# A change to a kernel

A Trainium2 kernel in Tile for eight cores. Each change is traced through the code before it is run; then its result is given, and at the end why.

## The inputs

From the reference program:

~~~python
D_MODEL = 1024
BATCH = 1
SEQ = 512
DEPTH = 2
CHUNK = 64
Q_BLOCK = 128
N_A_LAYERS = DEPTH // 2
N_B_LAYERS = DEPTH - N_A_LAYERS
CONV_WIDTH = 31
D_FF = 4 * D_MODEL
N_HEADS = 8
QK_NOPE_DIM = 128
QK_ROPE_DIM = 64
QK_HEAD_DIM = QK_NOPE_DIM + QK_ROPE_DIM
V_HEAD_DIM = 128
Q_LORA_RANK = 384
KV_LORA_RANK = 256
ROPE_BASE = 10000.0
RMS_EPS = 1e-6
LN_EPS = 1e-5
kernel_name = "yoco_conformer_conv_mla_hybrid"
_drawn_inputs = setup_float32
def setup_float32(seed: int = 0) -> dict:
    key = jax.random.key(0)
    ks = jax.random.split(key, 40)
    f32 = jnp.float32
    def nrm(k, shape, fan_in):
        return jax.random.normal(k, shape, f32) * (fan_in ** -0.5)
    def gain(k, shape):
        return 1.0 + 0.1 * jax.random.normal(k, shape, f32)
    def bias(k, shape):
        return 0.02 * jax.random.normal(k, shape, f32)
    D = D_MODEL
    return {
        "x": jax.random.normal(ks[0], (BATCH, SEQ, D), f32),
        "mix_pre_g": gain(ks[1], (DEPTH, D)),
        "mix_post_g": gain(ks[2], (DEPTH, D)),
        "ffn_pre_g": gain(ks[3], (DEPTH, D)),
        "ffn_post_g": gain(ks[4], (DEPTH, D)),
        "w_ff1": nrm(ks[5], (DEPTH, D, D_FF), D),
        "w_ff2": nrm(ks[6], (DEPTH, D_FF, D), D_FF),
        "conv_w_pw1": nrm(ks[7], (N_A_LAYERS, D, 2 * D), D),
        "conv_b_pw1": bias(ks[8], (N_A_LAYERS, 2 * D)),
        "conv_w_dw": nrm(ks[9], (N_A_LAYERS, CONV_WIDTH, D), CONV_WIDTH),
        "conv_b_dw": bias(ks[10], (N_A_LAYERS, D)),
        "conv_ln_g": gain(ks[11], (N_A_LAYERS, D)),
        "conv_ln_b": bias(ks[12], (N_A_LAYERS, D)),
        "conv_w_pw2": nrm(ks[13], (N_A_LAYERS, D, D), D),
        "conv_b_pw2": bias(ks[14], (N_A_LAYERS, D)),
        "mla_w_dq": nrm(ks[15], (N_B_LAYERS, D, Q_LORA_RANK), D),
        "mla_q_norm_g": gain(ks[16], (N_B_LAYERS, Q_LORA_RANK)),
        "mla_w_uq": nrm(ks[17], (N_B_LAYERS, Q_LORA_RANK, N_HEADS * QK_HEAD_DIM), Q_LORA_RANK),
        "mla_w_o": nrm(ks[18], (N_B_LAYERS, N_HEADS * V_HEAD_DIM, D), N_HEADS * V_HEAD_DIM),
        "kv_in_g": gain(ks[19], (D,)),
        "kv_w_dkv": nrm(ks[20], (D, KV_LORA_RANK), D),
        "kv_norm_g": gain(ks[21], (KV_LORA_RANK,)),
        "kv_w_kr": nrm(ks[22], (D, QK_ROPE_DIM), D),
        "kv_w_uk": nrm(ks[23], (KV_LORA_RANK, N_HEADS * QK_NOPE_DIM), KV_LORA_RANK),
        "kv_w_uv": nrm(ks[24], (KV_LORA_RANK, N_HEADS * V_HEAD_DIM), KV_LORA_RANK),
    }
def setup_float32(seed=0):
    import zlib
    import numpy as np
    out = dict(_drawn_inputs(seed))
    spreads = {}
    factors = {'conv_b_pw1': 2.948, 'conv_ln_b': 2.856, 'mla_q_norm_g': 3.893}
    for name, (base, spread) in spreads.items():
        noise = np.random.default_rng([zlib.crc32(name.encode()), seed]).standard_normal(out[name].shape)
        drawn = base * np.exp(spread * noise) if base else spread * noise
        out[name] = __import__('jax').numpy.asarray(drawn.astype(out[name].dtype))
    for name, factor in factors.items():
        out[name] = (out[name] * factor).astype(out[name].dtype)
    return out
def setup_inputs():
    return {k: jnp.asarray(v).astype(jnp.bfloat16) for k, v in setup_float32(0).items()}
~~~

## The kernel

This version passes the check below. Parts that the changes do not touch are left out, as marked.

~~~python
import numpy as np
import ml_dtypes
from concourse import mybir, bass
from concourse.libnrt import PhysicalAddress, get_dma_mask_from_physical, logical_to_physical_core_id
BF = mybir.dt.bfloat16
F32 = mybir.dt.float32
AF = mybir.ActivationFunctionType
OP = mybir.AluOpType
GRP = [list(range(8))]
ALL8 = ("core_a", "core_b", "hbm")
NARM = 128
RMS_EPS = 1e-6
LN_EPS = 1e-5
def input_shard_spec():
    return {
        "w_ff1": (None, None, "hbm"),
        "w_ff2": (None, "hbm", None),
        "conv_w_dw": (None, None, ALL8),
        "conv_b_dw": (None, ALL8),
        "mla_w_uq": (None, None, "hbm"),
        "mla_w_o": (None, "hbm", None),
        "kv_w_uk": (None, "hbm"),
        "kv_w_uv": (None, "hbm"),
    }
def peers(arm):
    base = arm.logical - arm.logical % 8
    rank = arm.logical % 8
    node = arm.node_id_4
    out = []
    for r in range(8):
        ph = logical_to_physical_core_id(base + r, node, trn_type="TRN2")
        pa = PhysicalAddress.from_phys(ph, node_id=node)
        out.append((r, ph, pa.rid, pa.pnc, get_dma_mask_from_physical(arm.pa.phys, ph)))
    return rank, out
def eight(m):
    bits = [e for e in range(16) if m >> e & 1]
    return sum(1 << e for e in bits[-8:])
C_C, C_S, C_SEL, C_CT, C_ST, C_MR, C_QI = 0, 64, 128, 192, 320, 448, 960
C_PM = 1088
C_W = 1090
def core_tables():
# ... lines 42 to 44 left out
    C = np.concatenate([cos, cos], 1)
    S = np.concatenate([-sin, sin], 1)
# ... lines 47 to 66 left out
def kernel(tc, ins, outs):
    nc = tc.nc
    V, A, G, T = nc.vector, nc.scalar, nc.gpsimd, nc.tensor
# ... lines 70 to 72 left out
    with tc.manual_schedule(), tc.sbuf_pool(name="sb", bufs=1) as pool, tc.sbuf_pool(name="wts", bufs=4) as wp, \
            tc.psum_pool(name="ps", bufs=8) as pp:
        def bank():
            return pp.tile([128, 512], F32, name="bk", tag="bk")
        def tbank():
            return pp.tile([128, 8, 128], BF, name="bk", tag="bk")
        def t8():
            return pool.tile([128, 4096], BF, name="t8", tag="t8", bufs=2)[:]
        def small(name, w=1):
            return pool.tile([128, w], F32, name=name)
        ex_u = pool.tile([128, 8, 128], BF, name="ex_u")
        ex_f = [[pool.tile([128, (768, 256)[h]], BF, name=f"ex_f{l}{h}") for h in range(2)] for l in range(2)]
        ex_o = [pool.tile([128, (768, 256)[h]], BF, name=f"ex_o{h}") for h in range(2)]
        ex_l = pool.tile([128, 3, 8, 64], BF, name="ex_l")
        ex_h = [pool.tile([128, 3, 512], BF, name=f"ex_h{h}") for h in range(2)]
        scr_w = pool.tile([128, 512], BF, name="scr_w")
# ... lines 89 to 91 left out
        def warm(n, w=512, b=None):
            wb = bank() if b is None else b
            for _ in range(n):
                T.matmul(wb[:, 0:w], scr_w[:, 0:128], scr_w[:, 0:w], start=True, stop=True)
        warm(8)
        shared = [ex_u[:], ex_l[:], ex_h[0][:], ex_h[1][:]] + [t[:] for l in ex_f for t in l] + [t[:] for t in ex_o]
        chain, held = [], []
        def after(i, f):
            tc.add_manual_dep(i.ins, f.ins.name,
                              mybir.DependencyInfo(mybir.DependencyClass.Sync, mybir.DependencyReason.DATA), reason="order")
        def hold(f):
            held.append(f)
        def load(dst, src, depth=4):
            i = nc.sync.dma_start(out=dst, in_=src)
            while held:
                after(i, held.pop())
            if len(chain) >= depth:
                tc.add_manual_dep(i.ins, chain[-depth].name,
                                  mybir.DependencyInfo(mybir.DependencyClass.Sync, mybir.DependencyReason.DATA),
                                  reason="queue depth")
            chain.append(i.ins)
        def tiny(dst, src):
            nc.sync.dma_start(out=dst, in_=src)
        ident = pool.tile([128, 128], BF, name="ident")
        xt = t8().rearrange("p (t d) -> p t d", t=4)
        RA_MP = 0
        R_MP, R_FP, R_KV, R_LG, R_LB, R_QN, R_KN = 0, 8, 24, 32, 40, 48, 51
        vecsA = pool.tile([8, 128], BF, name="vecsA")
        vecs1 = pool.tile([3, 128], BF, name="vecs1")
        vecsT = pool.tile([31, 128], BF, name="vecsT")
        vecsB = pool.tile([53, 128], BF, name="vecsB")
        nc.sync.dma_start(out=xt[:, 0, :], in_=x[0, 0:128, :])
        A.dma_start(out=vecsA[:], in_=ins["mix_pre_g"][0].rearrange("(k c) -> k c", c=128))
        A.dma_start(out=ident[:], in_=ident_d[:, :])
        A.dma_start(out=vecsT[:], in_=ins["conv_w_dw"][0])
# ... lines 127 to 130 left out
        G.dma_start(out=vecs1[0:2, :],
                    in_=ins["conv_b_pw1"][0].rearrange("(s c) -> s c", s=2)[:, bass.ds(gpid * 128, 128)])
        wpw1 = pool.tile([128, 2048], BF, name="t4", tag="t4", bufs=1)[:].rearrange("p (k c) -> p k c", k=8)
# ... lines 134 to 136 left out
        tab = pool.tile([128, C_W], BF, name="tab")
        x_own = pool.tile([128, 1024], BF, name="x_own")
        bpw2 = pool.tile([1, 1024], BF, name="bpw2")
        wpw2 = [wp.tile([128, 4, 1024], BF, name="w2", tag="w2") for _ in range(2)]
# ... lines 141 to 147 left out
        gbr = pool.tile([128, 1024], BF, name="gbr")
# ... lines 149 to 155 left out
        def load_gb(name, src):
            gb[name] = pool.tile([128, 1024], BF, name="gb", tag="gb", bufs=2)
            load(gb[name][:], src.partition_broadcast(128))
        load_gb("mpost0", ins["mix_post_g"][0])
        w1c, w2c = [[], []], [[], []]
        def load_w1(l, c, k0=0, k1=8):
            if k0 == 0:
                w1c[l].append(wp.tile([128, 8, 512], BF, name="w1", tag="w1"))
            w = w1c[l][c]
            src = ins["w_ff1"][l, :, c * 512:(c + 1) * 512].rearrange("(k p) c -> p k c", p=128)
            for k in range(k0, k1, 2):
                load(w[:, k:k + 2, :], src[:, k:k + 2, :])
        def load_w2(l, c, k0=0, k1=4):
            if k0 == 0:
                w2c[l].append(wp.tile([128, 4, 1024], BF, name="w2", tag="w2"))
            src = ins["w_ff2"][l, c * 512:(c + 1) * 512, :].rearrange("(k p) c -> p k c", p=128)
            for k in range(k0, k1):
                load(w2c[l][c][:, k, :], src[:, k, :])
        load_w1(0, 0)
        with tc.collective(replica_groups=GRP, shared_outs=shared, sems=10) as cc:
            def pair_send(sends):
                for arm in tc.SwitchCoreId([mybir.EngineType.Pool], n=NARM):
                    rank, ps = peers(arm)
                    r, ph, rid, pnc, m = ps[rank ^ 1]
                    for dst, src, sem in sends:
                        cc.remote_dma(dst[:], src[:], remote_sem=sem, pid=pnc, routing_id=rid, dma_engine_mask=m)
                for dst, src, sem in sends:
                    cc.wait_inc(sem, 16, acquire=[dst[:]])
            tsw = small("tsw", 2)
            V.memset(tsw[:], 1.0)
            def act_set(f):
                A.activation(tsw[:, 0:1], tsw[:, 1:2], f)
            mh = small("mh")
            V.memset(mh[:], -0.5)
            ones = pool.tile([128, 128], BF, name="ones")
            V.memset(ones[:], 1.0)
            onesD = pool.tile([128, 128], BF, name="onesD")
            V.memset(onesD[:, 0:64], 1.0 / 1024)
            V.memset(onesD[:, 64:128], -1.0 / 1024)
            up = pool.tile([128, 544], BF, name="up")
            V.memset(up[:, 0:32], 0.0)
            scr = pool.tile([128, 1024], BF, name="scr")
            scr2 = pool.tile([128, 1024], BF, name="scr2")
            def rsq(dst, src, scale, eps, w=1):
                tmp = pool.tile([128, w], F32, name="rsqt", tag="rsqt", bufs=4)
                V.tensor_scalar(tmp[:], src, scale, eps, OP.mult, OP.add)
                G.tensor_tensor(dst, tmp[:], mh[:], OP.pow)
            ident32 = pool.tile([128, 32], BF, name="ident32")
# ... lines 204 to 211 left out
            tapb = pool.tile([128, 31], BF, name="tapb")
            diag = pool.tile([128, 31, 32], BF, name="diag")
# ... lines 214 to 217 left out
            us = pool.tile([128, 8, 128], BF, name="us")
            crs = [pool.tile([128, 512], BF, name=f"crs{r}") for r in range(4)]
            xb = {}
            def xtrans(t):
                bs = xb[t] = [tbank()] if t < 3 else [tbank(), tbank()]
                for k in (range(8) if t < 3 else (4, 5, 6, 7, 0, 1, 2, 3)):
                    T.transpose(bs[k // 4 % len(bs)][:, k, :], xt[:, t, k * 128:(k + 1) * 128], ident[:])
            def gain_evac(t, k0, k1, b):
                V.tensor_tensor(xT[:, k0:k1, t * 128:(t + 1) * 128], b[:, k0:k1, :],
                                vA[:, RA_MP + k0:RA_MP + k1].unsqueeze(2).broadcast_to([128, k1 - k0, 128]), OP.mult)
            def xsq(t):
                A.activation(scr[:], xt[:, t, :], AF.Square, accum_out=ssq[:, t:t + 1])
            def xrs(t):
                rsq(rs[:, t:t + 1], ssq[:, t:t + 1], 1.0 / 1024, RMS_EPS)
            rdg = pool.tile([128, 4, 128], BF, name="rdg")
            def rdiag(t):
                V.tensor_scalar(rdg[:, t, :], ident[:], rs[:, t:t + 1], None, OP.mult)
            Rb = pool.tile([128, 512], F32, name="Rb")
            def rrow(hf):
                b = bank()
                for t in (2 * hf, 2 * hf + 1):
                    T.matmul(b[:, (t % 2) * 128:(t % 2 + 1) * 128], ones[:], rdg[:, t, :], start=True, stop=True)
                A.activation(Rb[:, hf * 256:hf * 256 + 256], b[:, 0:256], AF.Copy)
            pb1 = {}
            def pw1(hf, s):
                b = pb1[hf, s] = bank()
                for k in range(8):
                    T.matmul(b[:, 0:256], wpw1[:, k, s * 128:(s + 1) * 128], xT[:, k, hf * 256:hf * 256 + 256],
                             start=(k == 0), stop=(k == 7))
            ths = {}
            def glu_gate(hf):
                th = ths[hf] = pool.tile([128, 256], F32, name="th", tag="th", bufs=2)
                V.tensor_tensor(th[:], pb1[hf, 1][:, 0:256], Rb[:, hf * 256:hf * 256 + 256], OP.mult)
            def glu_sig(hf):
                A.activation(ths[hf][:], ths[hf][:], AF.Tanh, bias=bgH[:], scale=0.5)
                A.activation(ths[hf][:], ths[hf][:], AF.Copy, bias=0.5, scale=0.5)
            ats = {}
            def glu_out(hf, step):
                if step == 0:
                    ats[hf] = pool.tile([128, 256], F32, name="at", tag="at", bufs=2)
                    V.tensor_tensor(ats[hf][:], pb1[hf, 0][:, 0:256], Rb[:, hf * 256:hf * 256 + 256], OP.mult)
                else:
                    V.scalar_tensor_tensor(up[:, 30 + hf * 256:286 + hf * 256], ats[hf][:], v1[:, 0:1], ths[hf][:],
                                           OP.add, OP.mult)
            cr = []
            def conv():
                cr.extend(bank() for _ in range(4))
                for q in range(8):
                    for c in range(4):
                        j = q * 4 + c
                        if j > 30:
                            continue
                        for r in range(4):
                            T.matmul(cr[r][32 * c:32 * c + 32, :], diag[32 * r:32 * r + 32, j, :],
                                     up[32 * r:32 * r + 32, j:j + 512], start=(q == 0), stop=(j + 4 > 30),
                                     skip_group_check=True, tile_position=(32 * r, 32 * c))
            def conv_evac():
                for r in range(4):
                    if r % 2 == 0:
                        V.tensor_copy(crs[r][:], cr[r][:])
                    else:
                        A.activation(crs[r][:], cr[r][:], AF.Copy)
# ... lines 280 to 350 left out
            dgg = pool.tile([128, 8, 128], BF, name="dgg")
# ... lines 352 to 362 left out
            qrT = [pool.tile([128, 2, 128], BF, name=f"qrT{i}") for i in range(2)]
            latr = [pool.tile([128, 512], BF, name=f"latr{i}") for i in range(2)]
# ... lines 365 to 371 left out
            mr2 = pool.tile([128, 2], BF, name="mr2")
            mrow = pool.tile([128, 128], BF, name="mrow")
# ... lines 374 to 378 left out
            warm(6)
            cc.wait_inc(cc.sems[0], 16, acquire=[ex_u[:]])
            ub = ex_u
            sq = pool.tile([128, 8, 128], BF, name="sq")
# ... lines 383 to 395 left out
            dgl = pool.tile([128, 128], BF, name="dg", tag="dg", bufs=2)
# ... lines 397 to 403 left out
            rln = pool.tile([128, 128], BF, name="rln")
            V.tensor_copy(rln[:], rl_p[:, 0:128])
            warm(2)
            yn = pool.tile([128, 8, 128], BF, name="yn")
            sl = pool.tile([128, 8, 128], BF, name="sl")
            tn = pool.tile([128, 8, 128], BF, name="tn")
# ... lines 410 to 431 left out
            wdq = pool.tile([128, 8, 384], BF, name="wdq")
            wuq = pool.tile([128, 3, 768], BF, name="wuq")
            wuv = pool.tile([128, 2, 512], BF, name="wuv")
            tw = t8()
            wkv = tw[:, 0:2560].rearrange("p (k c) -> p k c", k=8)
            wuk = tw[:, 2560:3584].rearrange("p (k c) -> p k c", k=2)
            load_w2(0, 2)
            load(wkv[:, :, 0:256], ins["kv_w_dkv"][:, :].rearrange("(k p) c -> p k c", p=128))
            load(wkv[:, :, 256:320], ins["kv_w_kr"][:, :].rearrange("(k p) c -> p k c", p=128))
            load_w2(0, 3)
            dsrc = ins["mla_w_dq"][0].rearrange("(k p) c -> p k c", p=128)
            for k in (4, 6, 0, 2):
                load(wdq[:, k:k + 2], dsrc[:, k:k + 2])
            usrc = ins["mla_w_uq"][0].rearrange("(k p) c -> p k c", p=128)
            load(wuk[:], ins["kv_w_uk"][:, :].rearrange("(k p) c -> p k c", p=128))
            load_gb("fpost0", ins["ffn_post_g"][0])
            wo = t8().rearrange("p (k c) -> p k c", k=4)
            osrc = ins["mla_w_o"][0].rearrange("(k p) c -> p k c", p=128)
            wq4 = wuq[:].rearrange("p k (h c) -> p k h c", h=4)
            uqr = pool.tile([128, 3, 4, 64], BF, name="uqr")
            uqs = pool.tile([128, 3, 4, 64], BF, name="uqs")
            ukT = pool.tile([128, 4, 256], BF, name="ukT")
            class Post:
                def __init__(self, name, m, h_in, g, e2):
                    self.name, self.m, self.h_in, self.g, self.e2 = name, m, h_in, g, e2
                    self.st = small(name + "s", 8)
                    self.mg = pool.tile([128, 1024], BF, name="mg", tag="mg", bufs=2)
                    self.hT = None
                def square(self, i):
                    b, c0, w = self.m[i]
                    A.activation(scr[:, c0:c0 + w], b, AF.Square, accum_out=self.st[:, i:i + 1])
                def gain(self, i):
                    b, c0, w = self.m[i]
                    V.tensor_tensor(self.mg[:, c0:c0 + w], b, gb[self.g][:, c0:c0 + w], OP.mult)
                def acc(self, i):
                    st = self.st
                    V.tensor_scalar(st[:, 4 + i:5 + i], st[:, i:i + 1], 1.0 / 1024, self.e2 if i == 0 else st[:, 3 + i:4 + i],
                                    OP.mult, OP.add)
                def early(self):
                    self.square(0)
                    self.gain(1)
                    self.square(1)
                    self.acc(0)
                    self.gain(0)
                    self.acc(1)
                def last(self):
                    i, st = len(self.m) - 1, self.st
                    self.square(i)
                    A.activation(st[:, 3:4], st[:, i:i + 1], AF.Sqrt, bias=st[:, 3 + i:4 + i], scale=1.0 / 1024)
                    self.gain(i)
                    V.reciprocal(st[:, 7:8], st[:, 3:4])
                def base(self):
                    self.hT = [bank(), bank()]
                    for k in range(8):
                        T.matmul(self.hT[k // 4][:, (k % 4) * 128:(k % 4 + 1) * 128], self.h_in[:, k * 128:(k + 1) * 128], ident[:],
                                 start=(k % 4 == 0), stop=False, skip_group_check=True)
                def trans(self):
                    dg = pool.tile([128, 128], BF, name="dg", tag="dg", bufs=2)
                    V.tensor_scalar(dg[:], ident[:], self.st[:, 7:8], None, OP.mult)
                    for k in (4, 5, 6, 7, 0, 1, 2, 3):
                        T.matmul(self.hT[k // 4][:, (k % 4) * 128:(k % 4 + 1) * 128], self.mg[:, k * 128:(k + 1) * 128], dg[:],
                                 start=False, stop=True, skip_group_check=True)
                def evac(self, name, row, engs):
                    hT = pool.tile([128, 8, 128], BF, name="hT", tag="hT", bufs=2)
                    if row is not None:
                        def vg(k0, k1):
                            q = self.hT[k0 // 4][:].rearrange("p (k c) -> p k c", k=4)
                            V.tensor_tensor(hT[:, k0:k1, :], q[:, k0 % 4:k0 % 4 + k1 - k0, :],
                                            vT[:, row + k0:row + k1].unsqueeze(2).broadcast_to([128, k1 - k0, 128]), OP.mult)
                        def ag(k):
                            A.activation(hT[:, k, :], self.hT[k // 4][:, (k % 4) * 128:(k % 4 + 1) * 128], AF.Copy,
                                         scale=vT[:, row + k:row + k + 1])
                        ag(4)
                        vg(6, 8)
                        ag(5)
                        vg(0, 3)
                        ag(3)
                        return hT
                    for i in range(2):
                        o_ = hT[:, i * 4:i * 4 + 4, :].rearrange("p k c -> p (k c)")
                        if engs[i] == "V":
                            V.tensor_copy(o_, self.hT[i][:])
                        else:
                            A.activation(o_, self.hT[i][:], AF.Copy)
                    return hT
                def new_h(self, hs=(0, 1)):
                    if 0 in hs:
                        self.h = pool.tile([128, 1024], BF, name="hn", tag="hn", bufs=3)
                    hn = self.h
                    for h in hs:
                        ss = slice(h * 512, h * 512 + 512)
                        V.scalar_tensor_tensor(hn[:, ss], self.mg[:, ss], self.st[:, 7:8], self.h_in[:, ss], OP.mult, OP.add)
                    return hn
                def base_last(self):
                    self.hb = bank()
                    T.matmul(self.hb[:], ident[:], self.h_in[:, 512:1024], start=True, stop=False, skip_group_check=True)
                def new_h_last(self):
                    hn = pool.tile([128, 1024], BF, name="hn", tag="hn", bufs=3)
                    dg = pool.tile([128, 128], BF, name="dg", tag="dg", bufs=2)
                    V.tensor_scalar(dg[:], ident[:], self.st[:, 7:8], None, OP.mult)
                    T.matmul(self.hb[:], dg[:], self.mg[:, 512:1024], start=False, stop=True, skip_group_check=True)
                    V.scalar_tensor_tensor(hn[:, 0:512], self.mg[:, 0:512], self.st[:, 7:8], self.h_in[:, 0:512], OP.mult, OP.add)
                    A.activation(hn[:, 512:1024], self.hb[:], AF.Copy)
                    return hn
                def stat(self, name):
                    st = small(name, 3)
                    for h in range(2):
                        A.activation(scr[:, h * 512:h * 512 + 512], self.h[:, h * 512:h * 512 + 512], AF.Square,
                                     accum_out=st[:, (0, 2)[h]:(1, 3)[h]])
                    V.tensor_scalar(st[:, 1:2], st[:, 0:1], 1.0 / 1024, RMS_EPS, OP.mult, OP.add)
                    V.tensor_scalar(st[:, 1:2], st[:, 2:3], 1.0 / 1024, st[:, 1:2], OP.mult, OP.add)
                    return st
            def evac_out(ps, engs):
                sb = pool.tile([128, sum(w for _, w in ps)], BF, name=f"sb{len(ps)}", tag=f"sb{len(ps)}", bufs=2)
                o = 0
                for (b, w), e in zip(ps, engs):
                    if e == "V":
                        f = V.tensor_copy(sb[:, o:o + w], b)
                    else:
                        f = A.activation(sb[:, o:o + w], b, AF.Copy)
                    o += w
                return sb, f
            def pair_add(ps, ex):
                o = 0
                for b, w in ps:
                    T.matmul(b, ident[:], ex[:, o:o + w], start=False, stop=True, skip_group_check=True)
                    o += w
            def out_banks():
                bs = [bank(), bank(), bank()]
                pa = [(bs[0][:], 512), (bs[1][:, 0:256], 256)]
                pb = [(bs[2][:, 0:256], 256)]
                return pa, pb, [(bs[0][:], 0, 512), (bs[1][:, 0:256], 512, 256), (bs[2][:, 0:256], 768, 256)]
            def ffn(l, P0, hT, sems):
# ... lines 565 to 568 left out
                r = pool.tile([128, 16, 128], BF, name="r", tag="r")
                for c in range(4):
                    b = bank()
                    KF = (4, 6, 7, 5, 0, 1, 2, 3)
# ... lines 573 to 576 left out
                    for k, jj in seq:
                        T.matmul(b[:, jj * 128:(jj + 1) * 128], w1c[l][c][:, k, jj * 128:(jj + 1) * 128], hT[:, k, :],
                                 start=(k == 4 and (c > 0 or jj == 0)), stop=(k == 3), skip_group_check=(c == 0))
                    rr = pool.tile([128, 512], F32, name="rr", tag="rr", bufs=2)
                    A.activation(rr[:], b[:], AF.Relu)
                    V.tensor_tensor(r[:, c * 4:c * 4 + 4, :].rearrange("p k c -> p (k c)"), rr[:], rr[:], OP.mult)
                pa, pb, pieces = out_banks()
                P1 = Post(f"pf{l}", pieces, h, f"fpost{l}", e2[:])
                for j in range(16):
                    T.matmul(pa[0][0], r[:, j, :], w2c[l][j // 4][:, j % 4, 0:512], start=(j == 0), stop=(j == 15))
                    T.matmul(pa[1][0], r[:, j, :], w2c[l][j // 4][:, j % 4, 512:768], start=(j == 0), stop=(j == 15))
                if l == 0:
                    for k in range(8):
                        V.tensor_scalar(wkv[:, k, :], wkv[:, k, :], vT[:, R_KV + k:R_KV + k + 1], None, OP.mult)
                    for k in (4, 5, 6, 7, 0, 1, 2, 3):
                        (V if k >= 4 else G).tensor_scalar(wdq[:, k, :], wdq[:, k, :], vT[:, R_MP + k:R_MP + k + 1], None, OP.mult)
                sa, _ = evac_out(pa, "VA")
                if l == 0:
                    for k in range(2):
                        V.tensor_scalar(wuk[:, k, :], wuk[:, k, :], vT[:, R_KN + k:R_KN + k + 1], None, OP.mult)
                for j in range(16):
                    T.matmul(pb[0][0], r[:, j, :], w2c[l][j // 4][:, j % 4, 768:1024], start=(j == 0), stop=(j == 15))
                sb, f = evac_out(pb, "A")
                pair_send([(ex_f[l][0], sa, cc.sems[sems]), (ex_f[l][1], sb, cc.sems[sems + 1])])
                if l == 0:
                    hold(f)
                    for k in range(3):
                        load(wuq[:, k], usrc[:, k])
                    load(wuv[:], ins["kv_w_uv"][:, :].rearrange("(k p) c -> p k c", p=128))
                    for k in range(4):
                        load(wo[:, k], osrc[:, k])
                pair_add(pa, ex_f[l][0])
                if l == 0:
                    P1.base()
                else:
                    P1.base_last()
                P1.early()
                if l == 0:
                    for k in range(3):
# ... lines 616 to 618 left out
                pair_add(pb, ex_f[l][1])
                P1.last()
                if l == 0:
                    tb = tbank()
# ... lines 623 to 637 left out
            warm(1)
            hT = P0.evac("hT0", R_FP, "VA")
            P1 = ffn(0, P0, hT, 1)
            P1.trans()
            warm(2)
            hkv = hq = P1.evac("hkv", None, "VA")
            KO = (4, 5, 6, 7, 0, 1, 2, 3)
            kv, kvr, cq, lt, qn, qr = (bank() for _ in range(6))
            ql = [bank(), bank()]
            hsq = sq
            A.activation(hsq[:, 4:7], hkv[:, 4:7], AF.Square)
            V.tensor_tensor(hsq[:, 0:4], hkv[:, 0:4], hkv[:, 0:4], OP.mult)
            V.tensor_tensor(hsq[:, 7], hkv[:, 7], hkv[:, 7], OP.mult)
            for k in KO:
                T.matmul(kv[:, 0:256], hkv[:, k, :], wkv[:, k, 0:256], start=(k == 4), stop=(k == 3))
            for k in KO:
                T.matmul(kvr[:, 64:65], hsq[:, k, :], onesD[:, 0:1], start=(k == 4), stop=(k == 3), skip_group_check=True)
            for k in KO:
                T.matmul(kvr[:, 0:64], hkv[:, k, :], wkv[:, k, 256:320], start=(k == 4), stop=(k == 3))
            cqp = [cq[:, 0:128], cq[:, 128:256], ql[1][:, 0:128]]
            def cq_mm(j):
                for k in range(8):
                    T.matmul(cqp[j], wdq[:, k, j * 128:(j + 1) * 128], hq[:, k, :], start=(k == 0), stop=(k == 7))
# ... lines 661 to 664 left out
            ckv = pool.tile([128, 384], BF, name="ckv")
# ... lines 666 to 676 left out
            sel2 = pool.tile([128, 2, 64], BF, name="sel2")
# ... lines 678 to 687 left out
            cqT = pool.tile([128, 3, 128], BF, name="cqT")
            cqs = pool.tile([128, 3, 128], BF, name="cqs")
            for j in range(3):
                V.tensor_scalar(cqT[:, j, :], cqp[j], vT[:, R_QN + j:R_QN + j + 1], None, OP.mult)
            lsrc = pool.tile([128, 3, 64], BF, name="lsrc")
            hold(A.activation(lsrc[:].rearrange("p k c -> p (k c)"), lt[:, 0:192], AF.Copy))
            cc.remote_dma_broadcast_einops(ex_l[:], lsrc[:], remote_sem=cc.sems[3], repeat="R p k f -> S p k R f")
            load_gb("mpost1", ins["mix_post_g"][1])
            load_w1(1, 0)
            load_w1(1, 1)
            load_w1(1, 2)
            load_w1(1, 3, 0, 4)
            A.activation(cqs[:, 0:2].rearrange("p k c -> p (k c)"), cq[:, 0:256], AF.Square)
            A.activation(cqs[:, 2], cqp[2], AF.Square)
            for k in range(2):
                V.tensor_scalar(wuv[:, k, :], wuv[:, k, :], vT[:, R_KN + k:R_KN + k + 1], None, OP.mult)
            h1 = P1.new_h((0,))
            for hh in range(4):
# ... lines 706 to 714 left out
            qnT = pool.tile([128, 4, 128], BF, name="qnT")
# ... lines 716 to 718 left out
            G.tensor_tensor(qs[:, 1:2], qs[:, 1:2], mh[:], OP.pow)
            P1.new_h((1,))
            cc.wait_inc(cc.sems[3], 16, acquire=[ex_l[:]])
            for i in range(2):
                sl_ = slice(i * 64, i * 64 + 64)
                G.tensor_copy(latr[i][sl_, :], ex_l[sl_, 2].rearrange("p r c -> p (r c)"))
            qlT = pool.tile([128, 4, 2, 128], BF, name="qlT")
            for g2 in range(2):
# ... lines 727 to 730 left out
            qrt = pool.tile([128, 2, 2, 128], BF, name="qrt")
# ... lines 732 to 742 left out
            P = pv[:, 0:2048].rearrange("p (h c) -> p h c", h=4)
            PT = pv[:, 2048:4096].rearrange("p (h t c) -> p h t c", h=4, t=4)
            vv = pool.tile([128, 2048], BF, name="t4", tag="t4", bufs=1)[:].rearrange("p (k c) -> p k c", k=4)
            oT = pool.tile([128, 4, 128], BF, name="oT")
            vps = {}
            def score(hh):
                b = sc[hh]
                for k in range(2):
                    T.matmul(b[:], qlT[:, hh, k, :], lat[:, k, :], start=(k == 0), stop=False)
                T.matmul(b[:], qrT[hh % 2][:, hh // 2, :], latr[hh % 2][:], start=False, stop=True)
            def smax(hh):
                b = sc[hh]
                V.tensor_reduce(nmx[:, hh:hh + 1], b[:], mybir.AxisListType.X, OP.max)
                V.tensor_scalar(nmx[:, 4 + hh:5 + hh], nmx[:, hh:hh + 1], qs[:, 3:4], None, OP.mult)
                A.activation(P[:, hh, :], b[:], AF.Exp, bias=nmx[:, 4 + hh:5 + hh], scale=qs[:, 2:3], accum_out=nmx[:, 8 + hh:9 + hh])
            def vproj(t):
                b = vps[t] = bank()
                for k in range(2):
                    T.matmul(b[:], lat[:, k, t * 128:(t + 1) * 128], wuv[:, k, :], start=(k == 0), stop=(k == 1))
            def vevac(t):
                A.activation(vv[:, t, :], vps[t][:], AF.Copy)
            dgs = {}
            def recip(a, b):
                V.reciprocal(nmx[:, 12 + a:12 + b], nmx[:, 8 + a:8 + b])
            def pdiag(hh):
                dg = dgs[hh] = pool.tile([128, 128], BF, name="dgp", tag="dgp", bufs=4)
                V.tensor_scalar(dg[:], ident[:], nmx[:, 12 + hh:13 + hh], None, OP.mult)
            pts, ob = {}, {}
            def ptmm(hh):
                b = pts[hh] = bank()
                for t in range(4):
                    T.matmul(b[:, t * 128:(t + 1) * 128], P[:, hh, t * 128:(t + 1) * 128], dgs[hh][:], start=True, stop=True)
            def ptev(hh, eng):
                o_ = PT[:, hh].rearrange("p t c -> p (t c)")
                if eng == "V":
                    V.tensor_copy(o_, pts[hh][:])
                else:
                    A.activation(o_, pts[hh][:], AF.Copy)
            def pvmm(hh):
                ob[hh] = bank()
                for t in range(4):
                    T.matmul(ob[hh][:, 0:128], vv[:, t, hh * 128:(hh + 1) * 128], PT[:, hh, t, :],
                             start=(t == 0), stop=(t == 3))
            def pvev(hh, eng):
                src = ob[hh][:, 0:128]
                if eng == "V":
                    V.tensor_copy(oT[:, hh], src)
                else:
                    A.activation(oT[:, hh], src, AF.Copy)
# ... lines 792 to 801 left out
            smax(3)
            vproj(2)
            recip(0, 3)
            for hh in range(3):
                pdiag(hh)
                ptmm(hh)
            vproj(3)
# ... lines 809 to 824 left out
            pa, pb, pieces = out_banks()
            P2 = Post("p2", pieces, h1, "mpost1", RMS_EPS)
            for hh in range(4):
                T.matmul(pa[0][0], oT[:, hh, :], wo[:, hh, 0:512], start=(hh == 0), stop=(hh == 3))
                T.matmul(pa[1][0], oT[:, hh, :], wo[:, hh, 512:768], start=(hh == 0), stop=(hh == 3))
            sa, _ = evac_out(pa, "VA")
            for hh in range(4):
                T.matmul(pb[0][0], oT[:, hh, :], wo[:, hh, 768:1024], start=(hh == 0), stop=(hh == 3))
            sb, f = evac_out(pb, "A")
            act_set(AF.Sqrt)
            pair_send([(ex_o[0], sa, cc.sems[4]), (ex_o[1], sb, cc.sems[5])])
            hold(f)
            load_w1(1, 3, 4, 8)
            for c in range(3):
                load_w2(1, c)
            load_gb("fpost1", ins["ffn_post_g"][1])
            load_w2(1, 3)
            P2.base()
            warm(2)
            pair_add(pa, ex_o[0])
            P2.early()
            pair_add(pb, ex_o[1])
            P2.last()
            warm(5)
            P2.trans()
            warm(1)
            hT = P2.evac("hT1", R_FP + 8, "VA")
            P3 = ffn(1, P2, hT, 6)
            h3 = P3.new_h_last()
            fsem = (cc.sems[8], cc.sems[9])
            flags = small("flags", 4)
            for arm in tc.SwitchCoreId([mybir.EngineType.Pool], n=NARM):
                rank, ps = peers(arm)
                if rank >= 2:
                    r, ph, rid, pnc, mk = ps[0]
# ... lines 860 to 867 left out
            for h in range(2):
                for arm in tc.SwitchCoreId([mybir.EngineType.Pool], n=NARM):
                    if arm.logical % 8 == 0:
                        cc.wait_inc(fsem[h], 48, acquire=[ex_h[h][:]])
                fl.append(G.memset(flags[:, 1 + h:2 + h], 0.0))
        for h in range(2):
# ... lines 874 to 876 left out
~~~

## The check

Each version is built for the chip and then run in the instruction-level simulator with its race detector on. The run must end, and the outputs must be finite and agree with the reference within bounds. A version can fail by a data race, a semaphore race, a deadlock, NaN or inf, wrong values, a read of memory that it has not written, or a refusal by the build. The simulator fills memory that was never written with NaN and refuses most reads of bytes that still belong to an earlier tile. Tile gives a tile its slot at its first write; tiles of one tag take their slots in the order in which the code first writes them, while other ready work may be reordered; a deadlock over slots is found when the kernel is built. The race detector takes semaphore waits and drains, with what follows from them, as order. Queue order serves between TensorE's matmuls and transposes, except in the row-tile case below; on another engine it does not order a compute instruction's write after an earlier compute instruction's read, whatever the distance. It also counts as data races, when nothing orders them, two engines on one PSUM bank and 32-partition quadrant, reads included; two matmuls from different row tiles of one tiling mode into one bank and quadrant; and two Pool instructions in which different Q7 cores both read or both write the same 16 partitions, the cores being counted from each operand's start partition. A wait on an engine's compute instruction covers its earlier compute instructions. Most reads of SBUF or PSUM bytes last written under another tensor's name are refused, padding included.

## Change 1, to the kernel above

~~~diff
--- before.py
+++ after.py
@@ -81,8 +81,9 @@
         def small(name, w=1):
             return pool.tile([128, w], F32, name=name)
         ex_u = pool.tile([128, 8, 128], BF, name="ex_u")
-        ex_f = [[pool.tile([128, (768, 256)[h]], BF, name=f"ex_f{l}{h}") for h in range(2)] for l in range(2)]
-        ex_o = [pool.tile([128, (768, 256)[h]], BF, name=f"ex_o{h}") for h in range(2)]
+        PW = (512, 384, 128)
+        ex_f = [[pool.tile([128, w], BF, name=f"ex_f{l}{h}") for h, w in enumerate(PW)] for l in range(2)]
+        ex_o = [pool.tile([128, w], BF, name=f"ex_o{h}") for h, w in enumerate(PW)]
         ex_l = pool.tile([128, 3, 8, 64], BF, name="ex_l")
         ex_h = [pool.tile([128, 3, 512], BF, name=f"ex_h{h}") for h in range(2)]
         scr_w = pool.tile([128, 512], BF, name="scr_w")
@@ -172,7 +173,7 @@
             for k in range(k0, k1):
                 load(w2c[l][c][:, k, :], src[:, k, :])
         load_w1(0, 0)
-        with tc.collective(replica_groups=GRP, shared_outs=shared, sems=10) as cc:
+        with tc.collective(replica_groups=GRP, shared_outs=shared, sems=13) as cc:
             def pair_send(sends):
                 for arm in tc.SwitchCoreId([mybir.EngineType.Pool], n=NARM):
                     rank, ps = peers(arm)
@@ -436,15 +437,12 @@
             wkv = tw[:, 0:2560].rearrange("p (k c) -> p k c", k=8)
             wuk = tw[:, 2560:3584].rearrange("p (k c) -> p k c", k=2)
             load_w2(0, 2)
+            load_w2(0, 3)
+            load(wuk[:], ins["kv_w_uk"][:, :].rearrange("(k p) c -> p k c", p=128))
             load(wkv[:, :, 0:256], ins["kv_w_dkv"][:, :].rearrange("(k p) c -> p k c", p=128))
             load(wkv[:, :, 256:320], ins["kv_w_kr"][:, :].rearrange("(k p) c -> p k c", p=128))
-            load_w2(0, 3)
             dsrc = ins["mla_w_dq"][0].rearrange("(k p) c -> p k c", p=128)
-            for k in (4, 6, 0, 2):
-                load(wdq[:, k:k + 2], dsrc[:, k:k + 2])
             usrc = ins["mla_w_uq"][0].rearrange("(k p) c -> p k c", p=128)
-            load(wuk[:], ins["kv_w_uk"][:, :].rearrange("(k p) c -> p k c", p=128))
-            load_gb("fpost0", ins["ffn_post_g"][0])
             wo = t8().rearrange("p (k c) -> p k c", k=4)
             osrc = ins["mla_w_o"][0].rearrange("(k p) c -> p k c", p=128)
             wq4 = wuq[:].rearrange("p k (h c) -> p k h c", h=4)
@@ -467,13 +465,10 @@
                     st = self.st
                     V.tensor_scalar(st[:, 4 + i:5 + i], st[:, i:i + 1], 1.0 / 1024, self.e2 if i == 0 else st[:, 3 + i:4 + i],
                                     OP.mult, OP.add)
-                def early(self):
-                    self.square(0)
-                    self.gain(1)
-                    self.square(1)
-                    self.acc(0)
-                    self.gain(0)
-                    self.acc(1)
+                def step(self, i):
+                    self.square(i)
+                    self.gain(i)
+                    self.acc(i)
                 def last(self):
                     i, st = len(self.m) - 1, self.st
                     self.square(i)
@@ -541,26 +536,19 @@
                     V.tensor_scalar(st[:, 1:2], st[:, 0:1], 1.0 / 1024, RMS_EPS, OP.mult, OP.add)
                     V.tensor_scalar(st[:, 1:2], st[:, 2:3], 1.0 / 1024, st[:, 1:2], OP.mult, OP.add)
                     return st
-            def evac_out(ps, engs):
-                sb = pool.tile([128, sum(w for _, w in ps)], BF, name=f"sb{len(ps)}", tag=f"sb{len(ps)}", bufs=2)
-                o = 0
-                for (b, w), e in zip(ps, engs):
-                    if e == "V":
-                        f = V.tensor_copy(sb[:, o:o + w], b)
-                    else:
-                        f = A.activation(sb[:, o:o + w], b, AF.Copy)
-                    o += w
+            def evac_out(b, e):
+                w = b.shape[-1]
+                sb = pool.tile([128, w], BF, name=f"sb{w}", tag=f"sb{w}", bufs=2)
+                if e == "V":
+                    f = V.tensor_copy(sb[:], b)
+                else:
+                    f = A.activation(sb[:], b, AF.Copy)
                 return sb, f
-            def pair_add(ps, ex):
-                o = 0
-                for b, w in ps:
-                    T.matmul(b, ident[:], ex[:, o:o + w], start=False, stop=True, skip_group_check=True)
-                    o += w
+            def pair_add(b, ex):
+                T.matmul(b, ident[:], ex[:], start=False, stop=True, skip_group_check=True)
             def out_banks():
-                bs = [bank(), bank(), bank()]
-                pa = [(bs[0][:], 512), (bs[1][:, 0:256], 256)]
-                pb = [(bs[2][:, 0:256], 256)]
-                return pa, pb, [(bs[0][:], 0, 512), (bs[1][:, 0:256], 512, 256), (bs[2][:, 0:256], 768, 256)]
+                pbs = [bank()[:, 0:w] for w in PW]
+                return pbs, [(p, c0, w) for p, c0, w in zip(pbs, (0, 512, 896), PW)]
             def ffn(l, P0, hT, sems):
                 h = P0.new_h()
                 st = P0.stat(f"fst{l}")
@@ -580,43 +568,51 @@
                     rr = pool.tile([128, 512], F32, name="rr", tag="rr", bufs=2)
                     A.activation(rr[:], b[:], AF.Relu)
                     V.tensor_tensor(r[:, c * 4:c * 4 + 4, :].rearrange("p k c -> p (k c)"), rr[:], rr[:], OP.mult)
-                pa, pb, pieces = out_banks()
+                pbs, pieces = out_banks()
                 P1 = Post(f"pf{l}", pieces, h, f"fpost{l}", e2[:])
-                for j in range(16):
-                    T.matmul(pa[0][0], r[:, j, :], w2c[l][j // 4][:, j % 4, 0:512], start=(j == 0), stop=(j == 15))
-                    T.matmul(pa[1][0], r[:, j, :], w2c[l][j // 4][:, j % 4, 512:768], start=(j == 0), stop=(j == 15))
-                if l == 0:
-                    for k in range(8):
-                        V.tensor_scalar(wkv[:, k, :], wkv[:, k, :], vT[:, R_KV + k:R_KV + k + 1], None, OP.mult)
-                    for k in (4, 5, 6, 7, 0, 1, 2, 3):
-                        (V if k >= 4 else G).tensor_scalar(wdq[:, k, :], wdq[:, k, :], vT[:, R_MP + k:R_MP + k + 1], None, OP.mult)
-                sa, _ = evac_out(pa, "VA")
+                def ff2(i):
+                    c0 = pieces[i][1]
+                    for j in range(16):
+                        T.matmul(pbs[i], r[:, j, :], w2c[l][j // 4][:, j % 4, c0:c0 + PW[i]], start=(j == 0), stop=(j == 15))
+                ff2(0)
                 if l == 0:
                     for k in range(2):
                         V.tensor_scalar(wuk[:, k, :], wuk[:, k, :], vT[:, R_KN + k:R_KN + k + 1], None, OP.mult)
-                for j in range(16):
-                    T.matmul(pb[0][0], r[:, j, :], w2c[l][j // 4][:, j % 4, 768:1024], start=(j == 0), stop=(j == 15))
-                sb, f = evac_out(pb, "A")
-                pair_send([(ex_f[l][0], sa, cc.sems[sems]), (ex_f[l][1], sb, cc.sems[sems + 1])])
+                s0, f0 = evac_out(pbs[0], "V")
+                ff2(1)
                 if l == 0:
-                    hold(f)
-                    for k in range(3):
-                        load(wuq[:, k], usrc[:, k])
-                    load(wuv[:], ins["kv_w_uv"][:, :].rearrange("(k p) c -> p k c", p=128))
-                    for k in range(4):
-                        load(wo[:, k], osrc[:, k])
-                pair_add(pa, ex_f[l][0])
+                    hold(f0)
+                    load_gb("fpost0", ins["ffn_post_g"][0])
+                    for k in (4, 6):
+                        load(wdq[:, k:k + 2], dsrc[:, k:k + 2])
+                    for k in range(8):
+                        V.tensor_scalar(wkv[:, k, :], wkv[:, k, :], vT[:, R_KV + k:R_KV + k + 1], None, OP.mult)
+                s1, f1 = evac_out(pbs[1], "V")
+                ff2(2)
+                pair_add(pbs[0], ex_f[l][0])
                 if l == 0:
                     P1.base()
                 else:
                     P1.base_last()
-                P1.early()
+                s2, f2 = evac_out(pbs[2], "A")
+                P1.step(0)
+                pair_send([(e_, s_, cc.sems[sems + i]) for i, (e_, s_) in enumerate(zip(ex_f[l], (s0, s1, s2)))])
                 if l == 0:
+                    hold(f2)
+                    for k in (0, 2):
+                        load(wdq[:, k:k + 2], dsrc[:, k:k + 2])
+                    for k in range(3):
+                        load(wuq[:, k], usrc[:, k])
+                    load(wuv[:], ins["kv_w_uv"][:, :].rearrange("(k p) c -> p k c", p=128))
+                    for k in range(2):
+                        load(wo[:, k], osrc[:, k])
                     for k in range(3):
                         G.tensor_copy(uqs[:, k, :, 0:32], wq4[:, k, :, 160:192])
                         G.tensor_copy(uqs[:, k, :, 32:64], wq4[:, k, :, 128:160])
                         G.tensor_copy(uqr[:, k], wq4[:, k, :, 128:192])
-                pair_add(pb, ex_f[l][1])
+                pair_add(pbs[1], ex_f[l][1])
+                P1.step(1)
+                pair_add(pbs[2], ex_f[l][2])
                 P1.last()
                 if l == 0:
                     tb = tbank()
@@ -640,6 +636,10 @@
             P1 = ffn(0, P0, hT, 1)
             P1.trans()
             warm(2)
+            def dqfold(ks_):
+                for k in ks_:
+                    V.tensor_scalar(wdq[:, k, :], wdq[:, k, :], vT[:, R_MP + k:R_MP + k + 1], None, OP.mult)
+            dqfold(range(4, 8))
             hkv = hq = P1.evac("hkv", None, "VA")
             KO = (4, 5, 6, 7, 0, 1, 2, 3)
             kv, kvr, cq, lt, qn, qr = (bank() for _ in range(6))
@@ -648,6 +648,7 @@
             A.activation(hsq[:, 4:7], hkv[:, 4:7], AF.Square)
             V.tensor_tensor(hsq[:, 0:4], hkv[:, 0:4], hkv[:, 0:4], OP.mult)
             V.tensor_tensor(hsq[:, 7], hkv[:, 7], hkv[:, 7], OP.mult)
+            dqfold(range(4))
             for k in KO:
                 T.matmul(kv[:, 0:256], hkv[:, k, :], wkv[:, k, 0:256], start=(k == 4), stop=(k == 3))
             for k in KO:
@@ -656,8 +657,8 @@
                 T.matmul(kvr[:, 0:64], hkv[:, k, :], wkv[:, k, 256:320], start=(k == 4), stop=(k == 3))
             cqp = [cq[:, 0:128], cq[:, 128:256], ql[1][:, 0:128]]
             def cq_mm(j):
-                for k in range(8):
-                    T.matmul(cqp[j], wdq[:, k, j * 128:(j + 1) * 128], hq[:, k, :], start=(k == 0), stop=(k == 7))
+                for k in KO:
+                    T.matmul(cqp[j], wdq[:, k, j * 128:(j + 1) * 128], hq[:, k, :], start=(k == 4), stop=(k == 3))
             cq_mm(0)
             cq_mm(1)
             ks = small("ks", 8)
@@ -691,12 +692,12 @@
                 V.tensor_scalar(cqT[:, j, :], cqp[j], vT[:, R_QN + j:R_QN + j + 1], None, OP.mult)
             lsrc = pool.tile([128, 3, 64], BF, name="lsrc")
             hold(A.activation(lsrc[:].rearrange("p k c -> p (k c)"), lt[:, 0:192], AF.Copy))
-            cc.remote_dma_broadcast_einops(ex_l[:], lsrc[:], remote_sem=cc.sems[3], repeat="R p k f -> S p k R f")
+            cc.remote_dma_broadcast_einops(ex_l[:], lsrc[:], remote_sem=cc.sems[4], repeat="R p k f -> S p k R f")
+            for k in range(2, 4):
+                load(wo[:, k], osrc[:, k])
             load_gb("mpost1", ins["mix_post_g"][1])
-            load_w1(1, 0)
-            load_w1(1, 1)
-            load_w1(1, 2)
-            load_w1(1, 3, 0, 4)
+            for c in range(3):
+                load_w1(1, c)
             A.activation(cqs[:, 0:2].rearrange("p k c -> p (k c)"), cq[:, 0:256], AF.Square)
             A.activation(cqs[:, 2], cqp[2], AF.Square)
             for k in range(2):
@@ -718,7 +719,7 @@
             V.tensor_scalar(qs[:, 1:2], lt[:, 256:257], 1.0 / 384, ks[:, 3:4], OP.mult, OP.add)
             G.tensor_tensor(qs[:, 1:2], qs[:, 1:2], mh[:], OP.pow)
             P1.new_h((1,))
-            cc.wait_inc(cc.sems[3], 16, acquire=[ex_l[:]])
+            cc.wait_inc(cc.sems[4], 16, acquire=[ex_l[:]])
             for i in range(2):
                 sl_ = slice(i * 64, i * 64 + 64)
                 G.tensor_copy(latr[i][sl_, :], ex_l[sl_, 2].rearrange("p r c -> p (r c)"))
@@ -801,11 +802,11 @@
             smax(2)
             smax(3)
             vproj(2)
+            vproj(3)
             recip(0, 3)
             for hh in range(3):
                 pdiag(hh)
                 ptmm(hh)
-            vproj(3)
             for t in range(1, 4):
                 vevac(t)
             recip(3, 4)
@@ -822,36 +823,40 @@
             pvev(1, "A")
             pvev(2, "V")
             pvev(3, "A")
-            pa, pb, pieces = out_banks()
+            act_set(AF.Sqrt)
+            pbs, pieces = out_banks()
             P2 = Post("p2", pieces, h1, "mpost1", RMS_EPS)
-            for hh in range(4):
-                T.matmul(pa[0][0], oT[:, hh, :], wo[:, hh, 0:512], start=(hh == 0), stop=(hh == 3))
-                T.matmul(pa[1][0], oT[:, hh, :], wo[:, hh, 512:768], start=(hh == 0), stop=(hh == 3))
-            sa, _ = evac_out(pa, "VA")
-            for hh in range(4):
-                T.matmul(pb[0][0], oT[:, hh, :], wo[:, hh, 768:1024], start=(hh == 0), stop=(hh == 3))
-            sb, f = evac_out(pb, "A")
-            act_set(AF.Sqrt)
-            pair_send([(ex_o[0], sa, cc.sems[4]), (ex_o[1], sb, cc.sems[5])])
+            so = []
+            for i in range(3):
+                c0 = pieces[i][1]
+                for hh in range(4):
+                    T.matmul(pbs[i], oT[:, hh, :], wo[:, hh, c0:c0 + PW[i]], start=(hh == 0), stop=(hh == 3))
+                s_, f = evac_out(pbs[i], "VAV"[i])
+                so.append(s_)
+                if i == 0:
+                    hold(f)
+            pair_send([(e_, s_, cc.sems[5 + i]) for i, (e_, s_) in enumerate(zip(ex_o, so))])
             hold(f)
-            load_w1(1, 3, 4, 8)
+            load_w1(1, 3)
             for c in range(3):
                 load_w2(1, c)
             load_gb("fpost1", ins["ffn_post_g"][1])
             load_w2(1, 3)
             P2.base()
             warm(2)
-            pair_add(pa, ex_o[0])
-            P2.early()
-            pair_add(pb, ex_o[1])
+            pair_add(pbs[0], ex_o[0])
+            P2.step(0)
+            pair_add(pbs[1], ex_o[1])
+            P2.step(1)
+            pair_add(pbs[2], ex_o[2])
             P2.last()
             warm(5)
             P2.trans()
             warm(1)
             hT = P2.evac("hT1", R_FP + 8, "VA")
-            P3 = ffn(1, P2, hT, 6)
+            P3 = ffn(1, P2, hT, 8)
             h3 = P3.new_h_last()
-            fsem = (cc.sems[8], cc.sems[9])
+            fsem = (cc.sems[11], cc.sems[12])
             flags = small("flags", 4)
             for arm in tc.SwitchCoreId([mybir.EngineType.Pool], n=NARM):
                 rank, ps = peers(arm)
~~~

### Trace

1. Hunks, in the diff's order.
- `PW = (512, 384, 128)`: `ex_f` and `ex_o` go from two landing tiles to three.
- `sems=13` replaces 10.
- Loads: `load_w2(0, 3)` and `wuk` come earlier; `wdq` and `fpost0` move into `ffn`.
- `Post.early` becomes `step(i)`, with its order changed.
- `evac_out`, `pair_add`, `out_banks`: one piece each, tags `sb512`, `sb384`, `sb128`.
- `ffn`: three column passes `ff2(i)`; new places for folds, evacuations, `pair_add`, `base`, `pair_send`, loads.
- `dqfold` on Vector around `P1.evac`; `cq_mm` runs in `KO` order.
- Latent exchange on semaphore 4; `wo` rows 2 and 3 and `w1(1,3)` load later.
- `vproj(3)` before the `ptmm` calls.
- Output projection: three pieces on semaphores 5 to 7; second `ffn` from 8; final semaphores 11 and 12.

2. Widths and shapes. 512+384+128 = 1024, with starts 0, 512, 896. Each piece is at most 512 fp32, one bank. `zip(pbs, (0, 512, 896), PW)` matches `w2c[...][:, j % 4, c0:c0 + PW[i]]`: the last trip reads 896:1024. `shared` still flattens all of `ex_f` and `ex_o`. `b.shape[-1]` gives 512, 384, 128, so each `sb` equals its landing tile in width. This closes.

3. Semaphores. 0 serves `ex_u`; `ffn(0, P0, hT, 1)` takes 1, 2, 3; `ex_l` takes 4 in both send and wait; `ex_o` takes 5, 6, 7; `ffn(1, P2, hT, 8)` takes 8, 9, 10; `fsem` takes 11 and 12. That is 13, without reuse. Closed by `sems=13`.

4. Load queue: can a held load wait for something behind it? `hold(f0)` makes the `fpost0` load wait for the Vector copy of piece 0. That copy needs `ff2(0)`, which needs `w2c[0][0..3]`; `load_w2(0, 3)` is earlier on the queue. The `wuk` fold ahead of the copy on Vector needs `wuk`, also loaded earlier. The `wkv` folds need `wkv`, likewise earlier. `hold(f2)` gates `wdq` 0:4, `wuq`, `wuv` and `wo` 0:2; f2 needs only `ff2(2)`, and its Scalar predecessors need nothing behind that gate. No cycle shows here.

5. Slots of `gb`, bufs=2: `mpost0`, `fpost0`, `mpost1`, `fpost1`. `gb["fpost0"]` is now created after `Post(...)`, which only stores a string; the lookup occurs in `gain`, first called from `P1.step(0)`, after `load_gb`. `mpost1` then takes the slot of `mpost0`, last read by P0. Closed. Each `sb` tag has three uses over two slots; the third needs the first send done, which the first `ffn` passed long before.

6. `wdq`: `load(wdq[:, k:k + 2], ...)` for 4, 6 and later 0, 2 covers rows 0 to 7. `dqfold(range(4, 8))` and `dqfold(range(4))` fold each row once before `cq_mm(0)`. The old folds are removed from `ffn`, so there is no double scaling. `cq_mm` starts at k=4 and stops at k=3, the ends of `KO`. Closed.

7. `step`: square(0) writes st[0], acc(0) writes st[4] = st[0]/1024 + e2; square(1) and acc(1) give st[5] = st[1]/1024 + st[4]; `last` with i=2 reads st[2] and st[5]. The normalisation is complete. Closed by `bias=st[:, 3 + i:4 + i]`.

8. Is `ex_f[l][0]` written before `pair_add` reads it in `ffn`? The new order is
`ff2(2)`
`pair_add(pbs[0], ex_f[l][0])`
then `base`, `evac_out(pbs[2], "A")`, `P1.step(0)`, and only then `pair_send([(e_, s_, cc.sems[sems + i]) ...])`.
The helper's matmul is `T.matmul(b, ident[:], ex[:], start=False, ...)`, a TensorE read of all 512 columns of `ex_f00`. The bytes come from the peer's `cc.remote_dma(dst[:], src[:], remote_sem=sem, ...)`. Only `cc.wait_inc(sem, 16, acquire=[dst[:]])` binds their arrival to this core's reads, and it sits inside `pair_send`.

9. Follow l=0. `ex_f00` is declared at the top; no printed line before this point writes it: the warm matmuls read `scr_w`, and the first exchange fills `ex_u`. Semaphore 1 has had no wait. Dependencies are recorded in traced order, so when the matmul is traced it finds no acquire of `ex_f00` to wait for. The later acquire can follow the read, but cannot feed it. On TensorE the matmul follows `ff2(2)` and waits only for local work, such as `ident` and the Vector copy that read `pbs[0]`.

10. Could the peer's data arrive first by timing? Piece 0 is copied to `s0` after `ff2(0)`; `ff2(1)` and `ff2(2)` then stream 16·384 + 16·128 = 8192 columns, about 3.4 µs at 2.4 GHz. The Trainium skill puts the fixed cost of a DMA near 2 µs, mostly the write receipt, so arrival might beat the read if Pool sends piece 0 as soon as `s0` exists. If the switch block waits for all its sources, it also waits for `s2`, made by Scalar after `ff2(2)`; the matmul needs no such wait and comes first. Even an early arrival would be unordered: the Trainium skill says only the full increment of 16 means the data landed, and TensorE waits on no such count.

11. So the read meets unwritten bytes, NaN in the simulator, or at best an unordered remote write. The second call, `ffn(1, ...)`, repeats this with `ex_f[1][0]` and semaphore 8. In contrast, `pair_add(pbs[1], ...)` and `pair_add(pbs[2], ...)` stand after `pair_send`, and the output projection sends before all three adds.

12. Other places. `base_last` and `new_h_last` use columns 512:1024 of `mg`, filled by gains 1 and 2. `wo` rows 2 and 3 load before the projection. `w1(1,3)` moves whole behind the projection's copies, before `ffn(1)`. For `vproj(3)`, the four scores and four value banks fit eight; `smax(3)` precedes and releases the scores for `ptmm`; part of the surrounding bank use is left out. Parts of `ffn` are left out too, but the deciding sequence from `ff2(2)` through `pair_send` is printed.

13. Weighing: semaphore numbers, folds, slots and statistics close. The fault is the first-piece `pair_add` ahead of the send and wait, in both feed-forward layers. The missing order is certain on every schedule. Its likeliest first appearance is a read of `ex_f00` while nothing has been written there; a report as a data race with the remote write, or as NaN, is the alternative. The forecast is a failure by a read of unwritten memory.

Verdict before the run: it reads memory that it has not written, or goes out of bounds (chance of passing: 3 in 100).

### Result

The version read memory that it had not written, or went out of bounds.

~~~text
concourse.bass_interp.WorkerFailure: Worker process crashed during simulation: 1 (exit code 1), 2 (exit code 1), 3 (exit code 1), 4 (exit code 1), 5 (exit code 1), 6 (exit code 1), 7 (exit code 1), 8 (exit code 1)
Worker 1 raised RuntimeError: Attempt to read data for sbuf tensor ex_f00_106 (id: 7) accessed memory that's uninitialized
(The other workers' errors are in this exception's `raised`, and on stderr.)
~~~

## Trying a fix

Steps 8 and 9 found this fault. `ex_f00_106` is `ex_f[0][0]`, read by `pair_add(pbs[0], ex_f[l][0])` before `pair_send` declares its arrival; all eight workers crash alike. Step 11 names the `ex_f[1][0]` twin. The read and `P1.step(0)` must follow `pair_send`.

~~~diff
--- before.py
+++ after.py
@@ -590,5 +590,4 @@
                 s1, f1 = evac_out(pbs[1], "V")
                 ff2(2)
-                pair_add(pbs[0], ex_f[l][0])
                 if l == 0:
                     P1.base()
@@ -596,6 +595,7 @@
                     P1.base_last()
                 s2, f2 = evac_out(pbs[2], "A")
+                pair_send([(e_, s_, cc.sems[sems + i]) for i, (e_, s_) in enumerate(zip(ex_f[l], (s0, s1, s2)))])
+                pair_add(pbs[0], ex_f[l][0])
                 P1.step(0)
-                pair_send([(e_, s_, cc.sems[sems + i]) for i, (e_, s_) in enumerate(zip(ex_f[l], (s0, s1, s2)))])
                 if l == 0:
                     hold(f2)
~~~

In both layers the first matmul reading the landing tile is now traced after its `wait_inc`, so it waits for 16 counts, and `P1.step(0)` reads the full sum. The sends need only local copies, so no cycle appears. First writes of banks keep their order. The remaining risk is a fault hidden so far, such as the bank use around `vproj(3)`, part of which is left out; it looks small. Chance of passing: 87 in 100.

The patched version passed the check.

The refusal and the pass together bear out that the first-piece add had to be written after the `cc.wait_inc` that acquires its landing tile. "must follow `pair_send`" holds only because that wait sits inside the helper; the send itself does not order the read. The patched version was not run on a chip. The patch cures the fault in both layers. It gives up starting that add and `P1.step(0)` before the send. "all eight workers crash alike" is shown for exit code 1 only: the tensor is printed for worker 1 alone. The pass does not test `vproj(3)` on its own.

## Why change 1 failed

By default `cc.wait_inc` executes nothing, and this core's later reads and writes of the `acquire=` buffers wait for the count. In the kernel before change 1 the add stood after `pair_send`, and that order protected it.

On a chip the result could be wrong too (not run): the Trainium skill's overview says unsynchronised engines are ordered only by semaphores, and its DMA page that only the full 16 means all data has landed. The matmul could add stale SBUF contents.

The trace in hindsight. Steps 8 and 9 decided it.

Step 12 says "`base_last` and `new_h_last` use columns 512:1024 of `mg`", which is false; `base_last` reads `self.h_in[:, 512:1024]`, and `new_h_last` also reads `mg[:, 0:512]`. The verdict is untouched.

Recounted: 16·384 + 16·128 = 8192 columns, 3.4 µs at 2.4 GHz; 13 semaphores.

Step 10's switch-block timing was a guess. Step 5's last reader of `mpost0` and step 12's bank count rest partly on left-out lines. The result settles step 13: a refused uninitialized read came first, not NaN or a reported race. Step 11's second call is the same line and is mended in the patched version.

To carry over. When a pipelining edit moves a consumer of remotely sent data relative to its send helper, check that the `cc.wait_inc` naming that buffer in `acquire=` is still written before the first read, since an acquire written later orders nothing before it.
